# A change to a kernel

A Trainium2 kernel in raw Bass. Each change is traced through the code before it is run; then its result is given, and at the end why.

## The inputs

From the reference program:

~~~python
D_MODEL = 1024
BATCH = 1
SEQ = 512
DEPTH = 2
N_CONV_LAYERS = DEPTH // 2
N_ATTN_LAYERS = DEPTH - N_CONV_LAYERS
CONV_WIDTH = 3
HEAD_DIM = 64
N_HEADS = D_MODEL // HEAD_DIM
BRANCHES = ((128, 1), (512, 4), (2048, 16))
N_BRANCHES = len(BRANCHES)
Q_WIDTH = N_BRANCHES * N_HEADS * HEAD_DIM
D_FF = -(-8 * D_MODEL // (3 * 256)) * 256
ROPE_THETA = 10000.0
RMS_EPS = 1e-6
NEG_INF = -1e30
DEPTH_2 = 1
D_MIX = D_MODEL
N_Q_HEADS = 8
N_KV_HEADS = 2
Q_PER_KV = N_Q_HEADS // N_KV_HEADS
D_ATTN = N_Q_HEADS * HEAD_DIM
D_CONV = D_MIX - D_ATTN
CONV_WIDTH_2 = 31
WINDOW = 128
BLOCK = 128
N_BUCKETS = 32
MAX_EXACT = N_BUCKETS // 2
MAX_DISTANCE = 128
D_FF_2 = int(math.ceil(8 * D_MODEL / 3 / 256) * 256)
EPS = 1e-6
D_Q = N_Q_HEADS * HEAD_DIM
D_KV = N_KV_HEADS * HEAD_DIM
D_IN = D_Q + 2 * D_KV + 2 * D_CONV
_drawn_inputs = setup_inputs
def setup_inputs(seed=0):
    out = dict(first_inputs(seed))
    for name, value in second_inputs(seed + 1).items():
        if name != "x":
            out[name + "_2"] = value
    return out
def setup_inputs(seed=0):
    import zlib
    import numpy as np
    out = dict(_drawn_inputs(seed))
    spreads = {}
    factors = {'ffn_post_g_2': 3.055, 'conv_dw_b_2': 3.68, 'conv_ln_b_2': 7.568, 'attn_sinks_2': 8.0}
    for name, (base, spread) in spreads.items():
        noise = np.random.default_rng([zlib.crc32(name.encode()), seed]).standard_normal(out[name].shape)
        drawn = base * np.exp(spread * noise) if base else spread * noise
        out[name] = __import__('jax').numpy.asarray(drawn.astype(out[name].dtype))
    for name, factor in factors.items():
        out[name] = (out[name] * factor).astype(out[name].dtype)
    return out
~~~

## The kernel

This version passes the check below. Parts that the changes do not touch are left out, as marked.

~~~python
import itertools
import math
from contextlib import ExitStack
import numpy as np
import concourse.bass as bass
from concourse import mybir
F32 = mybir.dt.float32
F32R = mybir.dt.float32r
BF16 = mybir.dt.bfloat16
I32 = mybir.dt.int32
ACT = mybir.ActivationFunctionType
ALU = mybir.AluOpType
AX = mybir.AxisListType
P = 128
S = 512
D = 1024
KC = D // P
D_FF = 2816
FC = D_FF // P
HD = 64
HALF = HD // 2
EPS = 1e-6
NEG = -1e30
# ... lines 24 to 26 left out
CB = C2 // P
PE_BLOCK = CB - 1
PE_TAPS = [16, 15]
OUT2_BANK = [4, 5, 6, 7, 0, 1, 2, 3]
UNIT = 2048
GROUP = 9
WARM = 30
MOVE = 8 * 16
PIECES = 4
CONV_IN = 0
CONV_OUT = CONV_IN + 12
FFN_A = CONV_OUT + 4
DOWN_A = FFN_A + FC
QKV = DOWN_A + FC // 2
ATT_OUT = QKV + 4 * GROUP
FFN_B = ATT_OUT + 4
DOWN_B = FFN_B + FC
# ... lines 44 to 48 left out
FFN_C = OUT2B + 2
DOWN_C = FFN_C + FC
UNITS = DOWN_C + FC // 2
EV_GROUP = 8
EV_CONV, EV_FFN_A = 0, 12
EV_QKV = EV_FFN_A + FC
EV_FFN_B = EV_QKV + 4 * EV_GROUP
EV_IN2 = EV_FFN_B + FC
EV_FFN_C = EV_IN2 + 7
G_MIX_PRE, G_MIX_POST, G_FFN_PRE, G_FFN_POST = 0, 16, 32, 48
G_KV = 64
G2_MIX_PRE, G2_MIX_POST, G2_FFN_PRE, G2_FFN_POST = 72, 80, 88, 96
CONVW = 104
INV_FREQ = CONVW + TAPS1 * KC
PCOLS = INV_FREQ + 1
CDW = 0
CDB = CDW + TAPS2 * CB
LNG = CDB + CB
LNB = LNG + CB
SINK = LNB + CB
P2COLS = SINK + 8
POST_GAIN = [None, G_MIX_POST, G_FFN_POST, G_MIX_POST + KC, G_FFN_POST + KC, G2_MIX_POST, G2_FFN_POST]
LAST_ROWS = [None, FFN_A - 1, QKV - 1, FFN_B - 1, IN2 - 1, FFN_C - 1, UNITS - 1]
KEPT = [(), (1, 2, 3), (1, 2, 3), (), (1, 2, 3), (), (1, 2, 3, 4, 5, 6, 7)]
Y_ORDER = [[4, 5, 6, 7, 0, 1, 2, 3] if len(kept) == 3 else list(range(KC)) for kept in KEPT]
def copied_count(t, i):
    return sum(KC - len(kept) for kept in KEPT[1:t]) + i + 1
def slot(u):
    if u - 1 in LAST_ROWS[1:]:
        return 2
    return 3 if u - 2 in LAST_ROWS[1:] else u % 2
PI_CLAMP = 3.1415925
TWO_PI_1, TWO_PI_2, TWO_PI_3 = 6.28125, 1.9350051879882812e-3, 3.0199159819567528e-7
class SelfOrder:
    def __init__(self, eng, sem):
        self.eng, self.sem, self.n, self.i, self.per = eng, sem, 0, None, 0
    def mark(self, ins):
        ins.then_inc(self.sem, 1)
        self.n += 1
    def value(self, back=0):
        v = self.n - back
        return v if self.i is None else self.per * self.i + v
    def wait(self, back=0):
        self.eng.wait_ge(self.sem, self.value(back))
    def link(self, ins):
        self.mark(ins)
        self.wait()
    def enter(self, i, per):
        self.i, self.per, self.start = i, per, self.n
    def leave(self, turns):
        assert self.n - self.start == self.per, (self.n - self.start, self.per)
        self.i = None
        self.n = self.start + self.per * turns
def run(i, per, v):
    return v if i is None else per * i + v
PAIR_STEPS = (["S0"], ["S1"], ["S2"], ["S3"], ["MAXPERM", "S4"], ["T4", "S5"], ["V4", "T5", "S6"],
              ["V5", "T6", "S7"], ["V6", "T7", "FACTOR"], ["V7", "FACTORPERM"], ["T0"], ["V0", "T1"],
              ["V1", "T2"], ["V2", "T3"], ["V3"], ["OUT"])
ITEM_ORDER = {4: 0, 5: 1, 6: 2, 7: 3, 0: 4, 1: 5, 2: 6, 3: 7}
GROUP_STEPS = [(pair, names) for pair in range(2) for names in PAIR_STEPS]
# ... lines 109 to 121 left out
FILL_A = 1
FILL_B = 20
def fill_of(n):
    if FILL_A <= n < FILL_A + 2 * KC:
        return 0, (n - FILL_A) // 2, (n - FILL_A) % 2
    if FILL_B <= n < FILL_B + KC:
        return 1, n - FILL_B, 1
    return None
def program(nc, x_t, pos, w_all, par, par2, masks, ident_c, zr_c, rel, onehot, skew, out_t):
    ctx = ExitStack()
    with ctx:
        cursor = [-(-nc.sbuf_base // 32) * 32]
        def sb(name, shape, dt=F32, at=None):
            size = int(np.prod(shape[1:])) * (2 if dt == BF16 else 4)
            if at is None:
                at = cursor[0]
                cursor[0] += -(-size // 32) * 32
            assert at + size <= nc.sbuf_usable_end, (name, at + size)
            return nc.alloc_sbuf_tensor_at(name, shape, dt, offset=at)
        def sem(name):
            return ctx.enter_context(nc.semaphore(name))
# ... lines 143 to 151 left out
        ff_hi = sb("ff_hi", [P, FC, S], F32R)
        ff_lo = sb("ff_lo", [P, FC, S], F32R)
# ... lines 154 to 182 left out
        work = sb("work", [P, 6, S])
# ... lines 184 to 191 left out
        ones = sb("ones", [P, P])
# ... lines 193 to 195 left out
        ACC, TMP, RQ = 0, 3, 5
# ... lines 197 to 200 left out
        def p_slot(it, a):
            return p0[:, a, it, :] if it < 4 else pq[:, a, :] if it % 2 == 0 else r_pre_p[:, a, :]
# ... lines 203 to 209 left out
        PADDED = TAPS2 - 1 + S
# ... lines 211 to 219 left out
        bank = [ctx.enter_context(nc.psum_tensor(f"bank{i}", [P, S], F32)) for i in range(8)]
        w_landed = [sem(f"w_landed{p}") for p in range(2)]
        w_rounded = sem("w_rounded")
        w_split = sem("w_split")
        unit_done = sem("unit_done")
        evac = sem("evac")
        first_landed = [sem(f"first_landed{n}") for n in range(PIECES)]
        first_rounded = sem("first_rounded")
        first_split = sem("first_split")
        par_loaded = sem("par_loaded")
        tables_loaded = sem("tables_loaded")
        par2_loaded = sem("par2_loaded")
        skew_written = sem("skew_written")
        bias_loaded = sem("bias_loaded")
        out_written = sem("out_written")
        consts_ready = sem("consts_ready")
        casts_ready = sem("casts_ready")
        y_done = sem("y_done")
        y_copied = sem("y_copied")
        ysq_done = sem("ysq_done")
        yacc_done = sem("yacc_done")
        ystat_done = sem("ystat_done")
        yr_ready = sem("yr_ready")
        h_ready = sem("h_ready")
        xhi_done = sem("xhi_done")
        x_ready = sem("x_ready")
        xsq_done = sem("xsq_done")
        xacc_done = sem("xacc_done")
        xstat_done = sem("xstat_done")
        xr_ready = sem("xr_ready")
        mixf_ready = sem("mixf_ready")
        mixhi_done = sem("mixhi_done")
        mix_ready = sem("mix_ready")
        silu_done = sem("silu_done")
        fff_ready = sem("fff_ready")
        ffhi_done = sem("ffhi_done")
        ff_ready = sem("ff_ready")
        angle_ready = sem("angle_ready")
# ... lines 258 to 316 left out
        PRE_GAIN = [G_MIX_PRE, G_FFN_PRE, None, G_FFN_PRE + KC, G2_MIX_PRE, G2_FFN_PRE]
        def parts_of(u):
            if not QKV <= u < ATT_OUT:
                return [(slice(0, UNIT), None)]
            lam = (u - QKV) % GROUP
            col = G_MIX_PRE + KC if lam < 6 and lam % 2 == 0 else G_KV
            if lam < 7:
                return [(slice(256 * k, 256 * k + 256), gain(col + k)) for k in range(KC)]
            half = KC // 2
            return [(slice(512 * k, 512 * k + 512), gain(col + half * (lam - 7) + k)) for k in range(half)]
        def gain(col):
            return par_s[:, col:col + 1]
        def pair_count(group, pair, per, n):
            return per * (2 * group + pair) + n
        V0_BANKS = (bank[0], bank[1])
        V12_BANKS = (bank[4], bank[5], bank[6], bank[7])
        def score_bank(group, it, a):
            return bank[a]
        def piece(n):
            return slice(n * UNIT // PIECES, (n + 1) * UNIT // PIECES)
        @block.sync
        def _(sp):
            sp.dma_start(par_s[:], par).then_inc(par_loaded, 16)
            for n in range(PIECES):
                part, rows = piece(n), slice(2 * n, 2 * n + 2)
                for p in range(2):
                    sp.dma_start(w_raw[p][:, part], w_all[p][:, part]).then_inc(first_landed[n], 16)
                sp.dma_start(h[:, rows, :], x_t[rows].rearrange("m p s -> p m s")).then_inc(first_landed[n], 16)
            sp.dma_start(ident[:], ident_c).then_inc(tables_loaded, 16)
            sp.dma_start(zr[:], zr_c).then_inc(tables_loaded, 16)
            sp.dma_start(mask_f[:], masks).then_inc(tables_loaded, 16)
            sp.dma_start(rel_s[0:33, :], rel).then_inc(tables_loaded, 16)
            sp.dma_start(onehot_s[0:33, :], onehot).then_inc(tables_loaded, 16)
            sp.dma_start(pos_i[:], pos.to_broadcast([P, S])).then_inc(tables_loaded, 16)
            with sp.Fori(1, UNITS // 2) as i:
                for p in range(2):
                    sp.wait_ge(w_split, 2 * i + (p - 1))
                    sp.dma_start(w_raw[p][:], w_all[2 * i + p]).then_inc(w_landed[p], 16)
            sp.wait_ge(w_split, UNITS - 2)
            sp.dma_start(w_raw[0][:], w_all[UNITS - 1]).then_inc(w_landed[0], 16)
            for m in range(KC):
                sp.wait_ge(h_ready, KC * 5 + m + 1)
                sp.dma_start(out_t[m], h[:, m, :]).then_inc(out_written, 16)
            sp.wait_ge(out_written, 16 * KC)
        @block.gpsimd
        def _(pool):
            pool.memset(ones[:], 1.0).then_inc(consts_ready, 1)
            pool.memset(eps_t[:], EPS).then_inc(consts_ready, 1)
            pool.wait_ge(b_rowcopied, 1)
            for n in range(8):
                pool.wait_ge(unit_done, CONV_IN + 4 + n)
                pool.dma_start(skew[n:n + 1], erow[n:n + 1, :].unsqueeze(1).to_broadcast([1, P, 384])).then_inc(skew_written, 16)
            pool.wait_ge(skew_written, 16 * 8)
            pool.wait_ge(unit_done, IN2)
            pool.dma_start(par2_s[:], par2).then_inc(par2_loaded, 16)
            pool.wait_ge(unit_done, IN2 + 2)
            for n in range(8):
                flat = skew[n].rearrange("q x -> (q x)")[127:127 + P * 383]
                pool.dma_start(bias2[:, n, :], flat.rearrange("(q x) -> q x", x=383)[:, 0:256]).then_inc(bias_loaded, 16)
        @block.scalar
        def _(act):
            order = SelfOrder(act, act_order)
            def round_unit(u, i=None, per=0):
                p = u % 2
                act.wait_ge(w_landed[p], run(i, 8 * per, 16 * (u // 2)))
                if u - 1 in LAST_ROWS[1:]:
                    act.wait_ge(unit_done, u - 2)
                elif u - 2 in LAST_ROWS[1:] or u - 3 in LAST_ROWS[1:]:
                    act.wait_ge(unit_done, u - 3)
                elif u >= 2:
                    act.wait_ge(unit_done, run(i, per, u - 1))
                round_parts(u, parts_of(u), True)
            def round_parts(u, parts, last):
                for part, g in parts:
                    ins = nc.scalar.activation(w_hi[slot(u)][:, part], w_raw[u % 2][:, part], ACT.Copy,
                                               scale=1.0 if g is None else g)
                if last:
                    ins.then_inc(w_rounded, 1)
            def round_piece(u, n):
                if n == 0:
                    act.wait_ge(w_landed[u % 2], 16 * (u // 2))
                    act.wait_ge(unit_done, u - 1)
                round_parts(u, parts_of(u)[2 * n:2 * n + 2], n == 3)
            def rstd(stat, out, width, ready):
                order.link(nc.scalar.activation(out, stat, ACT.Ln, bias=eps_t[:], scale=1.0 / width))
                nc.scalar.activation(out, out, ACT.Exp, scale=-0.5).then_inc(ready, 1)
            def post_norm(t):
                for i, m in enumerate(Y_ORDER[t]):
                    if m not in KEPT[t]:
                        act.wait_ge(y_copied, copied_count(t, i))
                    elif i < KC - 1:
                        act.wait_ge(y_done, 7 * (t - 1) + i + 1)
                    else:
                        act.wait_ge(unit_done, LAST_ROWS[t] + 1)
                    if i >= 3:
                        act.wait_ge(yacc_done, 6 * (t - 1) + i - 2)
                    dst = work[:, ACC if i == 0 else 1 + i % 2, :]
                    nc.scalar.activation(dst, bank[m][:] if m in KEPT[t] else y[:, m, :],
                                         ACT.Square).then_inc(ysq_done, 1)
                    if i == 2 and t < 6:
                        round_unit(LAST_ROWS[t] + 3)
                act.wait_ge(ystat_done, t)
                rstd(bank[0][:], work[:, RQ, :], D, yr_ready)
            def pre_norm_block(t, m):
                scale = 1.0 if PRE_GAIN[t] is None else gain(PRE_GAIN[t] + m)
                nc.scalar.activation(x_hi[:, m, :], h[:, m, :], ACT.Copy, scale=scale).then_inc(xhi_done, 1)
                if m >= 3:
                    act.wait_ge(xacc_done, 7 * t + m - 2)
                dst = work[:, ACC if m == 0 else 1 + m % 2, :]
                nc.scalar.activation(dst, h[:, m, :], ACT.Square).then_inc(xsq_done, 1)
            def pre_norm_rstd(t):
                if t == 0:
                    round_unit(2)
                act.wait_ge(xstat_done, t + 1)
                rstd(bank[3][:], r_pre[:], D, xr_ready)
            def pre_norm(t):
                for m in range(KC):
                    act.wait_ge(h_ready, KC * (t - 1) + m + 1)
                    pre_norm_block(t, m)
                pre_norm_rstd(t)
            def ffn(u0, ev, n, sil):
                def pair(l, i=None, first=False):
                    act.wait_ge(evac, run(i, 4, ev + l + 1))
                    for m in range(2):
                        nc.scalar.activation(work[:, 2 + m, :], work[:, m, :], ACT.Silu).then_inc(silu_done, 1)
                    if not first:
                        round_unit(u0 + l + 2, i, 4)
                    for m in range(2):
                        act.wait_ge(fff_ready, run(i, 4, sil + l + m + 1))
                        c = l + m if i is None else 4 * i + (l + m)
                        nc.scalar.activation(ff_hi[:, c, :], work[:, 4 + m, :], ACT.Copy).then_inc(ffhi_done, 1)
                    round_unit(u0 + l + 3, i, 4)
                nc.scalar.preload_act_table(ACT.Silu)
                pair(0, first=True)
                with act.Fori(0, (FC - 2) // 4) as i:
                    pair(2, i)
                    pair(4, i)
            def down(u0):
                nc.scalar.preload_act_table_set("natural_log_exp_and_others")
                with act.Fori(0, 4) as i:
                    for l in range(2):
                        round_unit(u0 + l + 2, i, 2)
                for l in (8, 9, 10):
                    if u0 + l + 2 < UNITS:
                        round_unit(u0 + l + 2)
# ... lines 462 to 474 left out
            for l in range(12):
                if l == 5:
                    for n, dst in enumerate((sin_t, cos_t)):
                        act.wait_ge(angle_ready, n + 1)
                        nc.scalar.activation(dst[:], (work[:, 4, :], work[:, 5, :])[n], ACT.Sin).then_inc(trig_done, 1)
                    nc.scalar.preload_act_table_set("natural_log_exp_and_others")
                if l % 3 == 2:
                    for m in range(2):
                        b = 2 * (l // 3) + m
                        act.wait_ge(mixf_ready, b + 1)
                        nc.scalar.activation(mix_hi[:, b, :], cg[:, m, :], ACT.Copy).then_inc(mixhi_done, 1)
                if l:
                    round_unit(l + 2)
# ... lines 488 to 499 left out
                def cnt(per, n):
                    return pair_count(group, pair, per, n)
# ... lines 502 to 521 left out
            def move_qk(group):
                act.wait_ge(rope_done, 6 * group + 6)
                for half in range(2):
                    for j in range(4):
                        at = 64 * (j % 2) + 32 * half
                        act.dma_start(qk[at:at + 32, j // 2::2, :],
                                      qk_next[32 * j:32 * j + 32, half::2, :]).then_inc(qk_moved, 16)
# ... lines 529 to 542 left out
            def mix_hi_block(b):
                act.wait_ge(at_out, 2 * b + 3)
                nc.scalar.activation(mix_hi[:, b, :], o_t[:, b, :], ACT.Copy).then_inc(mixhi_done, 1)
            act.wait_ge(qk_moved, MOVE * 4)
            for b in range(6):
                mix_hi_block(b)
            round_unit(ATT_OUT)
            for n, (pair, names) in enumerate(GROUP_STEPS):
# ... lines 551 to 560 left out
                if fill and fill[0] == 0 and fill[2]:
# ... lines 562 to 564 left out
                    else:
                        act.wait_ge(unit_done, ATT_OUT + 2)
                    nc.scalar.activation(part[:, m, :], bank[2 + m % 2][:], ACT.Copy).then_inc(fill_saved, 1)
                    if m == KC - 1:
                        round_unit(ATT_OUT + 2)
# ... lines 570 to 581 left out
            for l in range(7):
# ... lines 583 to 588 left out
                if l == 4:
                    act.wait_ge(gated, 1)
                    nc.scalar.activation(u_hi[:], u2[:, PE_BLOCK, 0:PADDED],
                                         ACT.Copy).then_inc(uhi_done, 1)
            def exponentials(t):
                lo = P if t == 0 else 0
                act.wait_ge(b_negmax, t + 1)
                x = p2s[t % 2]
                for hh in range(8):
                    nc.scalar.activation(x[:, hh, lo:256], x[:, hh, lo:256], ACT.Exp, scale=-1.0,
                                         bias=nm2s[t % 2][:, hh:hh + 1],
                                         accum_out=l2s[t % 2][:, hh:hh + 1]).then_inc(b_exp, 1)
                nc.scalar.activation(es2s[t % 2], es2s[t % 2], ACT.Exp).then_inc(b_exp, 1)
            def tile_hi(t):
                act.wait_ge(b_av, t + 1)
                nc.scalar.activation(mix_hi[:, 0:4, t * P:(t + 1) * P],
                                     bank[6][:].rearrange("p (b c) -> p b c", b=4),
                                     ACT.Copy).then_inc(mixhi_done, 1)
            exponentials(0)
            for t in range(4):
# ... lines 609 to 611 left out
                for hh in range(4, 8):
                    act.wait_ge(b_exp, 9 * t + hh + 1)
                    nc.scalar.activation(x[:, hh, lo:256], x[:, hh, lo:256], ACT.Copy,
                                         scale=rl2[:, hh:hh + 1]).then_inc(b_prob, 1)
                if t:
                    act.wait_ge(b_av, t)
                for n in range(4):
# ... lines 619 to 621 left out
                    nc.scalar.activation(dst, bank[4 + n % 2][:].rearrange("p (h k) -> p h k", h=2)[:, :, lo:256],
                                         ACT.Copy).then_inc(b_ptcopy, 1)
                if t < 3:
                    exponentials(t + 1)
# ... lines 626 to 634 left out
            act.wait_ge(ln_sum, 1)
            nc.scalar.activation(work[:, 4, :], bank[0][:], ACT.Copy, scale=1.0 / C2).then_inc(ln_mean, 1)
            for b in range(CB):
                act.wait_ge(ln_cent, b + 1)
                nc.scalar.activation(ln_squares[:, 2 * b:2 * b + 2, :].rearrange("p a n -> p (a n)"),
                                     c2[:, b, :], ACT.Square).then_inc(ln_sq, 1)
            def save_part(n):
                act.wait_ge(part_done, n + 1)
                nc.scalar.activation(y[:, 4 + n, :], bank[2 + n % 2][:], ACT.Copy).then_inc(part_saved, 1)
            for n in range(2):
                save_part(n)
# ... lines 646 to 648 left out
            for b in range(CB):
                act.wait_ge(ln_scaled, b + 1)
                nc.scalar.activation(c2[:, b, :], c2[:, b, :], ACT.Silu, bias=par2_s[:, LNB + b:LNB + b + 1],
                                     scale=par2_s[:, LNG + b:LNG + b + 1]).then_inc(z_done, 1)
                act.wait_ge(z_done, b + 1)
                nc.scalar.activation(x_hi[:, b, :], c2[:, b, :], ACT.Copy).then_inc(zhi_done, 1)
            nc.scalar.preload_act_table_set("natural_log_exp_and_others")
            round_unit(PW2)
            for n in range(2, 4):
                save_part(n)
            round_unit(OUT2B)
            for m in range(4):
                if m < 3:
                    act.wait_ge(pw_done, m + 1)
                else:
                    act.wait_ge(unit_done, PW2 + 1)
                nc.scalar.activation(mix_hi[:, 4 + m, :], bank[m][:], ACT.Copy).then_inc(mixhi_done, 1)
            round_unit(OUT2B + 1)
            for l in range(2):
                round_unit(FFN_C + l)
            post_norm(5)
            pre_norm(5)
            ffn(FFN_C, EV_FFN_C, 2, 2 * FC)
            down(DOWN_C)
            post_norm(6)
        @block.vector
        def _(dve):
            order = SelfOrder(dve, dve_order)
            v = nc.vector
            def rest_unit(u, i=None, per=0):
                p = u % 2
                dve.wait_ge(w_rounded, run(i, per, u + 1))
                rest_parts(u, parts_of(u), True)
            def rest_piece(u, n):
                if n == 0:
                    dve.wait_ge(w_rounded, u + 1)
                rest_parts(u, parts_of(u)[n:n + 1], n == 7)
            def rest_parts(u, parts, last):
                p = slot(u)
                for part, g in parts:
                    hi, raw = w_hi[p][:, part].bitcast(F32), w_raw[u % 2][:, part]
                    if g is None:
                        ins = v.tensor_tensor(w_lo[p][:, part], raw, hi, ALU.subtract)
                    else:
                        ins = v.scalar_tensor_tensor(w_lo[p][:, part], raw, g, hi, ALU.mult, ALU.subtract)
                if last:
                    ins.then_inc(w_split, 1)
            def xlo(t, m):
                dve.wait_ge(xhi_done, KC * t + m + 1)
                hi = x_hi[:, m, :].bitcast(F32)
                if PRE_GAIN[t] is None:
                    ins = v.tensor_tensor(x_lo[:, m, :], h[:, m, :], hi, ALU.subtract)
                else:
                    ins = v.scalar_tensor_tensor(x_lo[:, m, :], h[:, m, :], gain(PRE_GAIN[t] + m), hi,
                                                 ALU.mult, ALU.subtract)
                ins.then_inc(x_ready, 1)
            def xadd(t, m):
                if m < 1:
                    return
                dve.wait_ge(xsq_done, KC * t + m + 1)
                if m > 1:
                    dve.wait_ge(xacc_done, 7 * t + m - 1)
                v.tensor_tensor(work[:, ACC, :], work[:, ACC, :], work[:, 1 + m % 2, :], ALU.add).then_inc(xacc_done, 1)
            def post_norm(t):
                last = LAST_ROWS[t]
                for i, m in enumerate(Y_ORDER[t]):
                    if m not in KEPT[t]:
                        if i < KC - 1:
                            dve.wait_ge(y_done, 7 * (t - 1) + i + 1)
                        else:
                            dve.wait_ge(unit_done, last + 1)
                    if m in KEPT[t]:
                        pass
                    elif t == 3:
                        v.tensor_tensor(y[:, m, :], part[:, m, :], bank[m][:], ALU.add).then_inc(y_copied, 1)
                    elif t != 5:
                        v.tensor_copy(y[:, m, :], bank[m][:]).then_inc(y_copied, 1)
                    elif m < 4:
                        v.tensor_copy(y[:, m, :], bank[OUT2_BANK[m]][:]).then_inc(y_copied, 1)
                    else:
                        dve.wait_ge(part_saved, m - 3)
                        v.tensor_tensor(y[:, m, :], y[:, m, :], bank[OUT2_BANK[m]][:], ALU.add).then_inc(y_copied, 1)
                    if i >= 2:
                        dve.wait_ge(ysq_done, KC * (t - 1) + i)
                        if i > 2:
                            dve.wait_ge(yacc_done, 6 * (t - 1) + i - 2)
                        v.tensor_tensor(work[:, ACC, :], work[:, ACC, :], work[:, 1 + (i - 1) % 2, :],
                                        ALU.add).then_inc(yacc_done, 1)
                if last + 2 < UNITS:
                    rest_unit(last + 2)
                dve.wait_ge(yr_ready, t)
            def residual(t, m):
                src = bank[m][:] if m in KEPT[t] else y[:, m, :]
                order.mark(v.scalar_tensor_tensor(work[:, TMP + m % 2, :], src, gain(POST_GAIN[t] + m),
                                                  work[:, RQ, :], ALU.mult, ALU.mult))
                if t < 6 and m == 1:
                    xlo(t, 0)
                order.wait()
                v.tensor_tensor(h[:, m, :], h[:, m, :], work[:, TMP + m % 2, :], ALU.add).then_inc(h_ready, 1)
            def transition(t):
                post_norm(t)
                for m in range(KC):
                    residual(t, m)
                    if t < 6 and m >= 2:
                        xlo(t, m - 1)
                        xadd(t, m - 2)
                if t < 6:
                    xlo(t, KC - 1)
                    xadd(t, KC - 2)
                    xadd(t, KC - 1)
                    rest_unit(LAST_ROWS[t] + 3)
            def scaled(dst, src, r=None):
                return v.tensor_tensor(dst, src, r_pre[:] if r is None else r, ALU.mult)
            def banks_of(l):
                n = 2 * ((l + 2) % 4)
                return bank[n], bank[n + 1]
            def ffn(u0, ev, t, sil):
                def pair(l, i=None, first=False):
                    dve.wait_ge(unit_done, run(i, 4, u0 + l + 1))
                    b = banks_of(l)
                    scaled(work[:, 0, :], b[0][:])
                    scaled(work[:, 1, :], b[1][:]).then_inc(evac, 1)
                    if not first:
                        rest_unit(u0 + l + 2, i, 4)
                    dve.wait_ge(unit_done, run(i, 4, u0 + l + 2))
                    b = banks_of(l + 1)
                    order.mark(scaled(work[:, 4, :], b[0][:]))
                    scaled(work[:, 5, :], b[1][:]).then_inc(evac, 1)
                    dve.wait_ge(silu_done, run(i, 4, sil + l + 2))
                    order.wait()
                    v.tensor_tensor(work[:, 4, :], work[:, 4, :], work[:, 2, :], ALU.mult).then_inc(fff_ready, 1)
                    dve.wait_ge(evac, run(i, 4, ev + l + 2))
                    v.tensor_tensor(work[:, 5, :], work[:, 5, :], work[:, 3, :], ALU.mult).then_inc(fff_ready, 1)
                    rest_unit(u0 + l + 3, i, 4)
                    for m in range(2):
                        dve.wait_ge(ffhi_done, run(i, 4, sil + l + m + 1))
                        c = l + m if i is None else 4 * i + (l + m)
                        v.tensor_tensor(ff_lo[:, c, :], work[:, 4 + m, :], ff_hi[:, c, :].bitcast(F32),
                                        ALU.subtract).then_inc(ff_ready, 1)
                dve.wait_ge(xr_ready, t + 1)
                pair(0, first=True)
                with dve.Fori(0, (FC - 2) // 4) as i:
                    order.enter(i, 2)
                    pair(2, i)
                    pair(4, i)
                order.leave((FC - 2) // 4)
            def down(u0):
                with dve.Fori(0, 4) as i:
                    for l in range(2):
                        rest_unit(u0 + l + 2, i, 2)
                rest_unit(u0 + 10)
                if u0 + 11 < UNITS:
                    rest_unit(u0 + 11)
# ... lines 802 to 825 left out
            def rotary_angles():
                order.link(v.tensor_copy(work[:, 3, :], pos_i[:]))
                order.link(v.tensor_scalar(ang[:], work[:, 3, :], gain(INV_FREQ), None, ALU.mult))
                for n in range(2):
                    r = work[:, 4 + n, :]
                    order.link(v.tensor_scalar(turn[:], ang[:], 1.0 / (2 * math.pi), 0.25 * n, ALU.mult, ALU.add))
                    src = ang[:]
                    for part in (TWO_PI_1, TWO_PI_2, TWO_PI_3):
                        order.link(v.scalar_tensor_tensor(r, turn[:], -part, src, ALU.mult, ALU.add))
                        src = r
                    order.link(v.tensor_scalar(r, r, 0.5 * math.pi * n, PI_CLAMP, ALU.add, ALU.min))
                    v.tensor_scalar(r, r, -PI_CLAMP, None, ALU.max).then_inc(angle_ready, 1)
# ... lines 838 to 909 left out
            def rotate_first(lam, b, group):
                f = 1.0 if lam % 2 else HD ** -0.5
                if group or lam:
                    dve.wait_ge(rope_done, 6 * group + lam)
                v.scalar_tensor_tensor(turned[:, 0, :], b[0][:], f, cos_t[:], ALU.mult, ALU.mult)
                return v.scalar_tensor_tensor(turned[:, 3, :], b[0][:], f, sin_t[:], ALU.mult, ALU.mult)
# ... lines 916 to 921 left out
                def seen(slot):
                    t_ = turned[:, slot, :]
                    return t_.rearrange("p (n r) -> p n r", r=4) if br else t_
# ... lines 925 to 929 left out
            def take_v(br, t, src):
                src = src.rearrange("p (a c d) -> p a c d", a=2, c=2)
                col = r_col[:, (4 if br == 0 else 0) + t:(4 if br == 0 else 0) + t + 1]
                dst = v1s[br][:, t, :, :].rearrange("p a (c d) -> p a c d", c=3)[:, :, 0:3:2, :]
                return v.tensor_scalar(dst, src, col, None, ALU.mult)
            def take_v0():
                for t in range(4):
                    ins = take_v(0, t, V0_BANKS[t // 2][:, (t % 2) * 256:(t % 2) * 256 + 256])
                ins.then_inc(evac, 1)
            def take_v12(t):
                for br in (1, 2):
                    ins = take_v(br, t, V12_BANKS[t][:, (br - 1) * 256:br * 256])
                if t == 3:
                    ins.then_inc(evac, 1)
            def attend(group, pair, name):
                def cnt(per, n):
                    return pair_count(group, pair, per, n)
# ... lines 947 to 1033 left out
                def rotate_unit(x):
                    dve.wait_ge(unit_done, u0 + x + 1)
                    if x == 0:
                        dve.wait_ge(qk_moved, MOVE * g)
                    rotate_second(x, (bank[2], bank[3]), g)
# ... lines 1039 to 1055 left out
            def mix_lo_block(b):
                dve.wait_ge(mixhi_done, KC + b + 1)
                v.tensor_tensor(mix_lo[:, b, :], o_t[:, b, :], mix_hi[:, b, :].bitcast(F32),
                                ALU.subtract).then_inc(mix_ready, 1)
# ... lines 1060 to 1100 left out
            def conv_taps(n):
                for tap, b in [taps.pop(0) for _ in range(min(n, len(taps)))]:
                    w = par2_s[:, CDW + tap * CB + b:CDW + tap * CB + b + 1]
                    src = u2[:, b, tap:tap + S]
                    if tap == 0:
                        ins = v.tensor_scalar(c2[:, b, :], src, w, par2_s[:, CDB + b:CDB + b + 1], ALU.mult, ALU.add)
                    else:
                        order.wait(1)
                        ins = v.scalar_tensor_tensor(c2[:, b, :], src, w, c2[:, b, :], ALU.mult, ALU.add)
                    order.mark(ins)
# ... lines 1111 to 1149 left out
            def logits(t):
                lo = P if t == 0 else 0
                x, nm2 = p2s[t % 2], nm2s[t % 2]
                dve.wait_ge(b_scores, t + 1)
                for hh in range(8):
                    ins = v.tensor_tensor_reduce(x[:, hh, lo:256], bank[hh // 2][:, (hh % 2) * 256 + lo:(hh % 2) * 256 + 256],
                                                 bias2[:, hh, lo:256], -HD ** -0.5, nsink[:, hh:hh + 1],
                                                 ALU.add, ALU.min, nm2[:, hh:hh + 1])
                ins.then_inc(b_logits, 1)
                dve.wait_ge(b_logits, t + 1)
                v.tensor_tensor(es2s[t % 2], par2_s[:, SINK:SINK + 8], nm2, ALU.add).then_inc(b_negmax, 1)
            def tile_lo(t):
                dve.wait_ge(mixhi_done, 2 * KC + t + 1)
                cols = slice(t * P, (t + 1) * P)
                v.tensor_tensor(mix_lo[:, 0:4, cols], bank[6][:].rearrange("p (b c) -> p b c", b=4),
                                mix_hi[:, 0:4, cols].bitcast(F32), ALU.subtract).then_inc(mix_ready, 1)
# ... lines 1166 to 1170 left out
            for t in range(4):
# ... lines 1172 to 1181 left out
                for hh in range(4):
                    v.tensor_scalar(x[:, hh, lo:256], x[:, hh, lo:256], rl2[:, hh:hh + 1], None,
                                    ALU.mult).then_inc(b_prob_dve, 1)
                if t < 3:
                    logits(t + 1)
# ... lines 1187 to 1198 left out
            for b in range(CB):
                dve.wait_ge(ln_cent, b + 1)
                dve.wait_ge(ln_sq, b + 1)
                v.tensor_tensor(c2[:, b, :], c2[:, b, :], work[:, 5, :], ALU.mult).then_inc(ln_scaled, 1)
            for b in range(CB):
                dve.wait_ge(zhi_done, b + 1)
                v.tensor_tensor(x_lo[:, b, :], c2[:, b, :], x_hi[:, b, :].bitcast(F32), ALU.subtract).then_inc(z_ready, 1)
            rest_unit(PW2)
            rest_unit(OUT2B)
            for m in range(4):
                dve.wait_ge(mixhi_done, 2 * KC + 4 + m + 1)
                v.tensor_tensor(mix_lo[:, 4 + m, :], bank[m][:], mix_hi[:, 4 + m, :].bitcast(F32),
                                ALU.subtract).then_inc(mix_ready, 1)
            rest_unit(OUT2B + 1)
            rest_unit(FFN_C)
            transition(5)
            ffn(FFN_C, EV_FFN_C, 5, 2 * FC)
            down(DOWN_C)
            transition(6)
        @block.tensor
        def _(pe):
            mm = nc.tensor.matmul
            def products(out, w, hi, lo, start, stop, flip=False, **kw):
                pairs = ((w[0], hi), (w[0], lo), (w[1], hi))
                for n, (a, b) in enumerate(pairs):
                    ins = mm(out, b if flip else a, a if flip else b,
                             start=start and n == 0, stop=stop and n == 2, **kw)
                return ins
            def weights(u, at, n=P):
                return w_hi[slot(u)][:, at:at + n], w_lo[slot(u)][:, at:at + n]
            def block_of(u, m, b, ks, hi=None, lo=None):
                hi, lo = (x_hi, x_lo) if hi is None else (hi, lo)
                for k in ks:
                    ins = products(b[m][:], weights(u, k * 256 + m * P), hi[:, k, :], lo[:, k, :], k == 0, k == KC - 1)
                return ins
            def banks_of(l):
                n = 2 * ((l + 2) % 4)
                return bank[n], bank[n + 1]
            def unit(u, l, ev, i=None, per=0, hi=None, lo=None):
                pe.wait_ge(w_split, run(i, per, u + 1))
                if l >= 4:
                    pe.wait_ge(evac, run(i, per, ev + l - 3))
                for m in range(2):
                    ins = block_of(u, m, banks_of(l), range(KC), hi, lo)
                ins.then_inc(unit_done, 1)
            def xstat(t):
                pe.wait_ge(xacc_done, 7 * (t + 1))
                mm(bank[3][:], ones[:], work[:, 0, :], start=True, stop=True).then_inc(xstat_done, 1)
            def first_units(t, u):
                early = 5
                if t:
                    for _ in range(WARM):
                        mm(bank[4][:, 0:3 * P], ident_b[:], mask_b[:], start=True, stop=True)
                    pe.wait_ge(w_split, u + 2)
                def first_piece(k):
                    if k % 2 == 0:
                        if k // 2 < PIECES - 1:
                            pe.wait_ge(first_split, k // 2 + 1)
                        else:
                            pe.wait_ge(w_split, 2)
                for k in range(early):
                    if t == 0:
# ... lines 1261 to 1277 left out
            def ffn(t, u0, ev):
                first_units(t, u0)
                with pe.Fori(0, (FC - 2) // 4) as i:
                    for l in range(2, 6):
                        pe.wait_ge(w_split, run(i, 4, u0 + l + 1))
                        pe.wait_ge(evac, run(i, 4, ev + max(l - 3, 0)))
                        for m in range(2):
                            ins = block_of(u0 + l, m, banks_of(l), range(KC))
                        ins.then_inc(unit_done, 1)
            def rows(u, c, hi, lo, start=False, i=None, taken={}, banks=range(KC)):
                pe.wait_ge(w_split, run(i, 2, u + 1))
                for kk in range(2):
                    n = 2 * c + kk if i is None else 2 * 2 * i + (2 * c + kk)
                    for m in banks:
                        if kk == 0 and m in taken:
                            pe.wait_ge(evac, taken[m])
                        ins = products(bank[m][:], weights(u, kk * D + m * P), hi[:, n, :], lo[:, n, :],
                                       start and kk == 0, False)
                ins.then_inc(unit_done, 1)
            def last_rows(t, u, c, hi, lo, banks=range(KC), parts=(0, 1)):
                pe.wait_ge(w_split, u + 1)
                for i, m in enumerate(Y_ORDER[t]):
                    for kk in parts:
                        n = 2 * c + kk
                        ins = products(bank[banks[m]][:], weights(u, kk * D + m * P), hi[:, n, :], lo[:, n, :],
                                       False, kk == 1)
                    if i < KC - 1:
                        ins.then_inc(y_done, 1)
                    else:
                        ins.then_inc(unit_done, 1)
                pe.wait_ge(yacc_done, 6 * t)
                mm(bank[0][:], ones[:], work[:, 0, :], start=True, stop=False)
                pe.wait_ge(ysq_done, KC * t)
                mm(bank[0][:], ones[:], work[:, 2, :], start=False, stop=True).then_inc(ystat_done, 1)
            def down(t, u0, ev, base):
                for c in range(2):
                    pe.wait_ge(ff_ready, base + 2 * c + 2)
                    rows(u0 + c, c, ff_hi, ff_lo, start=c == 0, taken={0: ev - 2, 4: ev - 1, 6: ev} if c == 0 else {})
                with pe.Fori(0, 4) as i:
                    for c in (2, 3):
                        pe.wait_ge(ff_ready, run(i, 4, base + 2 * c + 2))
                        rows(u0 + c, c, ff_hi, ff_lo, i=i)
                pe.wait_ge(ff_ready, base + FC)
                last_rows(t, u0 + 10, 10, ff_hi, ff_lo)
            def projection(t, u0, ev, ready):
                for c in range(4):
                    pe.wait_ge(mix_ready, ready[c])
                    if c < 3:
                        rows(u0 + c, c, mix_hi, mix_lo, start=c == 0,
                             taken={4: ev - 2, 0: ev - 1, 2: ev} if c == 0 else {},
                             banks=[4, 5, 6, 7, 0, 1, 2, 3] if c == 0 else range(KC))
                    else:
                        last_rows(t, u0 + c, c, mix_hi, mix_lo)
            pe.wait_ge(consts_ready, 2)
            first_units(0, CONV_IN)
            pe.wait_ge(tables_loaded, 16 * 6)
            mm(bank[2][0:8, 0:384], rel_s[0:33, :], onehot_s[0:33, :], start=True, stop=True).then_inc(b_row, 1)
            pe.wait_ge(casts_ready, 2)
            pe.wait_ge(b_rowcopied, 1)
            for l in range(2, 12):
                unit(CONV_IN + l, l, EV_CONV)
            projection(1, CONV_OUT, EV_FFN_A, [2, 4, 6, 8])
# ... lines 1340 to 1346 left out
            def v0_unit(u):
                pe.wait_ge(w_split, u + 1)
                for t in range(4):
                    cols = slice(t * P, (t + 1) * P)
                    for k in range(KC):
                        ins = products(V0_BANKS[t // 2][:, (t % 2) * 256:(t % 2) * 256 + 256], weights(u, k * 256, 256),
                                       x_hi[:, k, cols], x_lo[:, k, cols], k == 0, k == KC - 1, flip=True)
                ins.then_inc(unit_done, 1)
            def v12_unit(u, half):
                pe.wait_ge(w_split, u + 1)
                for t in range(4):
                    cols = slice(t, S, 4)
                    for n in range(KC // 2):
                        k = half * (KC // 2) + n
                        ins = products(V12_BANKS[t][:], weights(u, n * 512, 512),
                                       x_hi[:, k, cols], x_lo[:, k, cols], k == 0, k == KC - 1, flip=True)
                ins.then_inc(unit_done, 1)
            def attend(group, pair, name):
                def cnt(per, n):
                    return pair_count(group, pair, per, n)
# ... lines 1367 to 1525 left out
            def conv_pe(count):
                for n, j in [diagonals.pop(0) for _ in range(count)]:
                    tap = PE_TAPS[0] * n + j
                    if j == 0:
                        pe.wait_ge(w_split, DIAG2 + n + 1)
                    ins = products(bank[7][:], weights(DIAG2 + n, j * P), u_hi[:, tap:tap + S], u_lo[:, tap:tap + S],
                                   tap == 0, tap == TAPS2 - 1)
                    if j == PE_TAPS[n] - 1:
                        ins.then_inc(unit_done, 1)
            def scores2(t):
                lo = P if t == 0 else 0
                if t:
                    pe.wait_ge(b_logits, t)
                for b in range(4):
                    for kv in range(2):
                        rows_ = slice(HD * kv, HD * kv + HD)
                        at = (b % 2) * 256
                        ins = mm(bank[2 * kv + b // 2][:, at + lo:at + 256], q2[rows_, b, t * P:(t + 1) * P],
                                 k2[rows_, (t - 1) * P + lo:(t + 1) * P], start=True, stop=True)
                ins.then_inc(b_scores, 1)
# ... lines 1546 to 1592 left out
            def attention_rows(c, m, b, start):
                for kk in range(2):
                    n = 2 * c + kk
                    ins = products(bank[b][:], weights(OUT2A + c, kk * D + m * P), mix_hi[:, n, :], mix_lo[:, n, :],
                                   start and kk == 0, m >= 4 and c == 1 and kk == 1)
                return ins
# ... lines 1599 to 1643 left out
def columns_unit(w, cols):
    k = w.shape[0] // P
    return w[:, cols].reshape(k, P, len(cols)).transpose(1, 0, 2).reshape(P, -1)
def rows_units(w):
    k = w.shape[0] // (2 * P)
    return list(w.reshape(k, 2, P, w.shape[1]).transpose(0, 2, 1, 3).reshape(k, P, UNIT))
# ... lines 1650 to 1657 left out
    def ffn(gate, up, down):
        for g in range(FC // 2):
            units.append(columns_unit(gate, 256 * g + r256))
            units.append(columns_unit(up, 256 * g + r256))
        units.extend(rows_units(down))
# ... lines 1663 to 1696 left out
def constants():
# ... lines 1698 to 1714 left out
    return masks, ident, zr, onehot, np.tile(inv_freq, 4)[:, None]
def kernel(**inputs):
# ... lines 1717 to 1720 left out
    def cols(x):
        return np.asarray(x).reshape(-1, P).T
# ... lines 1723 to 1726 left out
    par2 = np.concatenate([cols(a["conv_dw_2"]), cols(a["conv_dw_b_2"]), cols(a["conv_ln_g_2"]),
                           cols(a["conv_ln_b_2"]), np.tile(a["attn_sinks_2"][None, :], (P, 1))], 1)
# ... lines 1729 to 1741 left out
    aps = {n: nc.dram_tensor(n, x.shape, mybir.dt.from_np(x.dtype), kind="ExternalInput").ap()
           for n, x in arrays.items()}
    skew = nc.dram_tensor("skew", (8, P, 384), F32, kind="Internal").ap()
    out_t = nc.dram_tensor("out_t", (KC, P, S), F32, kind="ExternalOutput").ap()
# ... lines 1746 to 1749 left out
~~~

## The check

Each version is built for the chip and then run in the instruction-level simulator with its race detector on. The run must end, and the outputs must be finite and agree with the reference within bounds. A version can fail by a data race, a semaphore race, a deadlock, NaN or inf, wrong values, a read of memory that it has not written, or a refusal by the build. The simulator fills memory that was never written with NaN and refuses most reads of bytes that still belong to an earlier tile.

## Change 1, to the kernel above

~~~diff
--- before.py
+++ after.py
@@ -73,6 +73,7 @@
 Y_ORDER = [[4, 5, 6, 7, 0, 1, 2, 3] if len(kept) == 3 else list(range(KC)) for kept in KEPT]
 def copied_count(t, i):
     return sum(KC - len(kept) for kept in KEPT[1:t]) + i + 1
+HALVES = [slice(0, S // 2), slice(S // 2, S)]
 def slot(u):
     if u - 1 in LAST_ROWS[1:]:
         return 2
@@ -236,6 +237,14 @@
         casts_ready = sem("casts_ready")
         y_done = sem("y_done")
         y_copied = sem("y_copied")
+        end_done = sem("end_done")
+        end_sq = sem("end_sq")
+        end_copied = sem("end_copied")
+        end_acc = sem("end_acc")
+        end_stat = sem("end_stat")
+        end_r = sem("end_r")
+        end_scaled = sem("end_scaled")
+        end_ready = sem("end_ready")
         ysq_done = sem("ysq_done")
         yacc_done = sem("yacc_done")
         ystat_done = sem("ystat_done")
@@ -354,10 +363,13 @@
                     sp.dma_start(w_raw[p][:], w_all[2 * i + p]).then_inc(w_landed[p], 16)
             sp.wait_ge(w_split, UNITS - 2)
             sp.dma_start(w_raw[0][:], w_all[UNITS - 1]).then_inc(w_landed[0], 16)
-            for m in range(KC):
-                sp.wait_ge(h_ready, KC * 5 + m + 1)
-                sp.dma_start(out_t[m], h[:, m, :]).then_inc(out_written, 16)
-            sp.wait_ge(out_written, 16 * KC)
+            for hf in range(2):
+                for q in range(2):
+                    rows = slice(4 * q, 4 * q + 4)
+                    sp.wait_ge(end_ready, 2 * hf + q + 1)
+                    sp.dma_start(out_t[rows, :, HALVES[hf]].rearrange("m p s -> p m s"),
+                                 h[:, rows, HALVES[hf]]).then_inc(out_written, 16)
+            sp.wait_ge(out_written, 16 * 4)
         @block.gpsimd
         def _(pool):
             pool.memset(ones[:], 1.0).then_inc(consts_ready, 1)
@@ -670,7 +682,31 @@
             pre_norm(5)
             ffn(FFN_C, EV_FFN_C, 2, 2 * FC)
             down(DOWN_C)
-            post_norm(6)
+            def end_square(hf, m):
+                act.wait_ge(end_done, KC * hf + m + 1)
+                if m >= 3:
+                    act.wait_ge(end_acc, 6 * hf + m - 2)
+                dst = work[:, ACC if m == 0 else 1 + m % 2, HALVES[hf]]
+                nc.scalar.activation(dst, bank[m][:, HALVES[hf]], ACT.Square).then_inc(end_sq, 1)
+            def end_copy(hf, m):
+                nc.scalar.activation(y[:, m, HALVES[hf]], bank[m][:, HALVES[hf]], ACT.Copy,
+                                     scale=gain(POST_GAIN[6] + m)).then_inc(end_copied, 1)
+            def end_rstd(hf):
+                act.wait_ge(end_stat, hf + 1)
+                rstd(bank[hf][:, HALVES[0]], work[:, RQ, HALVES[hf]], D, end_r)
+            for m in range(KC):
+                end_square(0, m)
+                end_copy(0, m)
+            for m in range(KC):
+                end_square(1, m)
+                if m == 3:
+                    end_rstd(0)
+                elif m < 6:
+                    end_copy(1, m - (m > 3))
+            end_copy(1, 5)
+            end_rstd(1)
+            end_copy(1, 6)
+            end_copy(1, 7)
         @block.vector
         def _(dve):
             order = SelfOrder(dve, dve_order)
@@ -1214,7 +1250,30 @@
             transition(5)
             ffn(FFN_C, EV_FFN_C, 5, 2 * FC)
             down(DOWN_C)
-            transition(6)
+            def end_add(hf, m):
+                dve.wait_ge(end_sq, KC * hf + m)
+                if m > 2:
+                    dve.wait_ge(end_acc, 6 * hf + m - 2)
+                a, b = work[:, ACC, HALVES[hf]], work[:, 1 + (m - 1) % 2, HALVES[hf]]
+                v.tensor_tensor(a, a, b, ALU.add).then_inc(end_acc, 1)
+            def end_residual(hf, q):
+                rows, c = slice(4 * q, 4 * q + 4), HALVES[hf]
+                dve.wait_ge(end_copied, KC * hf + 4 * q + 4)
+                dve.wait_ge(end_r, hf + 1)
+                r = work[:, RQ, c].unsqueeze(1).to_broadcast([P, 4, S // 2])
+                v.tensor_tensor(y[:, rows, c], y[:, rows, c], r, ALU.mult).then_inc(end_scaled, 1)
+                dve.wait_ge(end_scaled, 2 * hf + q + 1)
+                v.tensor_tensor(h[:, rows, c], h[:, rows, c], y[:, rows, c], ALU.add).then_inc(end_ready, 1)
+            for m in range(2, KC):
+                end_add(0, m)
+            for m in (2, 3, 4):
+                end_add(1, m)
+            end_residual(0, 0)
+            for m in (5, 6, 7):
+                end_add(1, m)
+            end_residual(0, 1)
+            for q in range(2):
+                end_residual(1, q)
         @block.tensor
         def _(pe):
             mm = nc.tensor.matmul
@@ -1309,6 +1368,26 @@
                 mm(bank[0][:], ones[:], work[:, 0, :], start=True, stop=False)
                 pe.wait_ge(ysq_done, KC * t)
                 mm(bank[0][:], ones[:], work[:, 2, :], start=False, stop=True).then_inc(ystat_done, 1)
+            def end_stat_of(hf):
+                pe.wait_ge(end_copied, KC + hf + 1)
+                pe.wait_ge(end_acc, 6 * hf + 6)
+                mm(bank[hf][:, HALVES[0]], ones[:], work[:, ACC, HALVES[hf]], start=True, stop=False)
+                pe.wait_ge(end_sq, KC * hf + KC)
+                mm(bank[hf][:, HALVES[0]], ones[:], work[:, 2, HALVES[hf]], start=False, stop=True).then_inc(end_stat, 1)
+            def last_halves(u):
+                pe.wait_ge(w_split, u + 1)
+                for hf in range(2):
+                    c = HALVES[hf]
+                    for m in range(KC):
+                        if hf:
+                            pe.wait_ge(end_copied, m + 1)
+                        for kk in range(2):
+                            ins = products(bank[m][:, c], weights(u, kk * D + m * P), ff_hi[:, 20 + kk, c],
+                                           ff_lo[:, 20 + kk, c], False, kk == 1, skip_group_check=hf == 1)
+                        ins.then_inc(end_done, 1)
+                        if (hf, m) == (1, 3):
+                            end_stat_of(0)
+                end_stat_of(1)
             def down(t, u0, ev, base):
                 for c in range(2):
                     pe.wait_ge(ff_ready, base + 2 * c + 2)
@@ -1318,7 +1397,10 @@
                         pe.wait_ge(ff_ready, run(i, 4, base + 2 * c + 2))
                         rows(u0 + c, c, ff_hi, ff_lo, i=i)
                 pe.wait_ge(ff_ready, base + FC)
-                last_rows(t, u0 + 10, 10, ff_hi, ff_lo)
+                if t < 6:
+                    last_rows(t, u0 + 10, 10, ff_hi, ff_lo)
+                else:
+                    last_halves(u0 + 10)
             def projection(t, u0, ev, ready):
                 for c in range(4):
                     pe.wait_ge(mix_ready, ready[c])
~~~

### Trace

1. Hunks in order.
   - `HALVES`: column slices 0:256 and 256:512.
   - Eight semaphores `end_*`.
   - Sync: eight stores gated by `h_ready` become four [128,4,256] stores gated by `end_ready`. The final wait is 64.
   - Scalar: `post_norm(6)` becomes `end_square`, `end_copy` and `end_rstd` on `work` rows 0, 1, 2, 5, all of `y`, and all banks.
   - Vector: `transition(6)` becomes `end_add` and `end_residual` on `work`, `y`, `h`.
   - Tensor: new `end_stat_of` and `last_halves`. `down` picks `last_halves` for t = 6.

2. Removed increments. `last_rows` at t = 6 gave `y_done`, the last `unit_done` and `ystat_done`; `transition(6)` gave `h_ready`, `y_copied` and `yacc_done`. Does a remaining wait need them? The stores' `h_ready` waits are gone, and `round_unit` for t = 6 was already barred by `t < 6`. `rest_unit(last + 2)` was barred by `last + 2 < UNITS`. Sync's `w_split >= UNITS - 2` is fed by rest units that remain. No printed wait is orphaned.

3. Scalar against Tensor, first half. PE for m = 0 writes bank 0 columns 0:256 and raises `end_done` to 1. Scalar waits `KC * hf + m + 1` = 1, squares, then copies, raising `end_copied` to 1. Meanwhile PE is in bank 1. At m = 7 the wait is 8. PE never returns to a bank in half 0, so no collision there.

4. Does PE enter bank m again while Scalar reads it? `if hf: pe.wait_ge(end_copied, m + 1)` precedes it. For bank 0 this needs copy(0,0), for bank 3 copy(0,3), for bank 7 copy(0,7). The square of that bank precedes the copy on Scalar, a queue the Trainium skill (PSUM page) calls strict FIFO, and its `end_sq` is an earlier update of the same engine. In half 1, Scalar reads bank m after `end_done` 8 + m + 1, which PE raises on that bank's last product.

5. Accumulation bits. Earlier `rows` at c = 0 starts each bank over all 512 columns, so both halves have bits set. Products in both halves pass start False and therefore add. The statistic uses `start=True` on bank 0 columns 0:256, and per the PSUM page that clears bits of the whole bank. Does an unfinished sum lose its bits? For hf = 0 it is issued after (1,3), when bank 0's half 1 is complete. For hf = 1 it targets bank 1 after (1,7). Data is not cleared, and no later product adds to banks 0 or 1 except the second statistic matmul, on columns whose bits the first one just set.

6. Does the statistic hit a bank under Scalar's read? `end_copied >= KC + hf + 1` is 9 for bank 0, meaning copy(1,0) finished, and 10 for bank 1, meaning copy(1,1) finished. Both halves were read by then. Vector reads no bank here. `rstd` reads bank 0 or 1 after `end_stat`, and PE afterwards writes banks 4 to 7, then bank 1, never the bank being read.

7. Group checking. Half 0 ends with `stop` at kk = 1; half 1 adds with no new start, and carries `skip_group_check=hf == 1`. The keyword travels through `**kw` to `mm`. The two statistic matmuls form an ordinary start and stop pair. The exact rule for a partial-bank stop is not printed, so this is a residual risk only.

8. Square buffers. Square m goes to row 0 for m = 0, else 1 + m % 2. For m = 3 the destination is row 2, last holding square 1. `end_add(·,2)` reads row 1 + 1 % 2 = 2 and is accumulation 1; Scalar waits m - 2 = 1. For m = 7 it waits 5, which is `end_add(0,6)` reading row 2 with square 5. `end_add(0,7)` waits `end_sq` 7 and reads row 1 with square 6. Six adds cover squares 1 to 6, and square 7 stays in row 2 for the second matmul. For hf = 1 the offsets 6 and 8 reproduce this, with columns 256:512 disjoint from half 0 still being read by PE.

9. Vector's own order in `end_add`: m = 2 reads row 0 written by Scalar, covered by `end_sq >= 2`. m = 3 waits `end_acc` 1, and m = 7 waits 5. In half 1, m = 3 waits 7. Each is the immediately previous add.

10. Is there a cycle? Scalar reaches square(1,3) needing `end_acc` 7, that is `end_add(1,2)`, which needs `end_sq` 10, earlier on Scalar. Then `end_rstd(0)` needs `end_stat` 1, which needs `end_copied` 9, `end_acc` 6, `end_sq` 8, all earlier. Vector runs `end_add(1,4)` with `end_sq` 12, raised before `end_rstd(0)`, then `end_residual(0,0)` with `end_copied` 4 and `end_r` 1. Scalar's square(1,6) needs `end_acc` 10, which is `end_add(1,5)` after that residual, whose inputs are already available. Square(1,7) needs 11, `end_add(1,6)`, with `end_sq` 14 from square(1,5). `end_add(1,7)` needs 15. `end_stat_of(1)` needs `end_copied` 10, `end_acc` 12 and `end_sq` 16. Scalar then waits `end_stat` 2 after copy(1,5). No loop.

11. Copy order in half 1: m = 0, 1, 2 copy 0, 1, 2; m = 4 copies 3; m = 5 copies 4; then 5, 6, 7. All eight occur once in ascending order, so counts 12 and 16 for the residual mean rows 0–3 and 4–7.

12. Residual. `y` holds bank × gain; it is multiplied by r, with `end_scaled` 1, 2, 3, 4 awaited in turn, then added to `h`. Row 5 half hf is guarded by `end_r` hf + 1. `r` is [P,256] unsqueezed to [P,4,256] with a zero step on a free dimension, a legal read. The product in place uses identical patterns. The formula equals the old `src * gain * r + h`.

13. Overwriting row 5: Vector's last `ff_lo` read of `work[:, 5]` raises `ff_ready`; PE waits `base + FC` before `last_halves`, and Scalar gets `end_done` from PE. Row 2 is read by Vector for `fff_ready`, which Scalar awaited in `ffn`. Both are ordered.

14. `y` rows 1–7 are newly written at t = 6, where only row 0 was used before. Might their bytes be live? The allocation is left out, but t = 5 writes all rows and t = 2 and 4 write rows 0, 4–7 by the same stage of a down projection. Old Vector reads of `y` in `transition(5)` precede `h_ready`, which Scalar waited for in `pre_norm(5)`. Rows 1–3 over the ff tensors cannot be excluded from printed lines, yet nothing printed suggests it.

15. Stores. `end_ready` rises in order (0,0), (0,1), (1,0), (1,1), matching `2 * hf + q + 1`. Source and destination are both [128,4,256], and four stores give 64. The partition is dim 0 on the SBUF side. `rows` in Sync is a local name; in Tensor the function `rows` is untouched. Eight more semaphores are a small growth; the existing total is partly left out.

16. Weighing: no fault follows from the printed lines. The riskiest new access is the statistic written with `start=True` into bank 0 while other banks still accumulate; `pe.wait_ge(end_copied, KC + hf + 1)` closes it. Remaining doubts are the group check and the unseen placement of `y`. The forecast is a pass.

Verdict before the run: it passes the check (chance of passing: 85 in 100).

### Result

The version passed the check.

## Why change 1 passed

A near version failed with a data race:

~~~text
PsumBankConflict: PSUM bank conflict (core 0): Activation READ(bank0) and the earlier PE WRITE(bank0) both use PSUM bank 0, partitions 0-31, and nothing orders them: the earlier instruction is PE instruction #9489 and engine Activation is only synchronized with PE instructions through #9470.
Prior Instruction I-12687 :  PE Matmult wait:S[end_acc]>=6 out=[dt.float32@bank0_set:[[512, 128], [1, 256]]] in=[dt.float32@work_87_set:[[3072, 128], [1, 256]], dt.float32@ones_96_set:[[128, 128], [1, 128]]] start_tensor_calc=True stop_tensor_calc=False tile_size=(128, 128) tile_position=(0, 0) 
[cut]
~~~

From that version to this one:

~~~diff
--- before.py
+++ after.py
@@ -1370,4 +1370,5 @@
                 mm(bank[0][:], ones[:], work[:, 2, :], start=False, stop=True).then_inc(ystat_done, 1)
             def end_stat_of(hf):
+                pe.wait_ge(end_copied, KC + hf + 1)
                 pe.wait_ge(end_acc, 6 * hf + 6)
                 mm(bank[hf][:, HALVES[0]], ones[:], work[:, ACC, HALVES[hf]], start=True, stop=False)
~~~

The weakest place is bank 0 in the second half. After unit (1,3), `end_stat_of(0)` writes the first-half sum to `bank[0][:, HALVES[0]]`, while Scalar, but for the first wait of `end_stat_of`, could still be in `end_square(1, 0)` or `end_copy(1, 0)`, reading columns 256:512 of that bank. The columns are disjoint, but the message counts a conflict by bank and partitions, and the PSUM page gives the same rule for the chip: different engines must not access one bank × quadrant together, even at disjoint columns.

`pe.wait_ge(end_copied, KC + hf + 1)` asks for 9, which is `end_copy(1, 0)`, the last read of bank 0's accumulated columns.

The near version lacks only that line. Its first statistic matmul had `wait:S[end_acc]>=6`. The sixth add needs `end_sq` 7, from `end_square(0, 6)`, so it orders nothing of Scalar's second half. The message names this matmul as the prior PE write and an Activation read of bank 0. That read is likely `end_square(1, 0)` or `end_copy(1, 0)`, since the cut message does not name it.

For hf = 1 the other waits already suffice: `end_acc` 12 needs `end_sq` 15, from `end_square(1, 6)`, which Scalar issues after `end_copy(1, 1)` has read bank 1.

The trace in hindsight. The forecast was right. Step 6 decided it: 9 for bank 0 and 10 for bank 1 mean that both halves were read before the statistic matmul writes. Step 16 names the same line. The counts in steps 8 to 11 recount correctly, among them `end_acc` 7, 10 and 11 and `end_copied` 12 and 16. Step 7 left the group check open and step 14 the unseen placement of `y`; the pass settles both for the build and the simulator. Step 14 rested on left-out allocation lines, and step 15 on a semaphore total that is partly left out.

To carry over. When a finished PSUM bank is reused for a statistic while another engine still drains its other columns, check that the matmul's waits cover that engine's last read of the whole bank; a wait on the statistic's SBUF inputs alone may not reach it.
